# A change to a kernel

A Trainium2 kernel in raw Bass. Each change is traced through the code before it is run; then its result is given, and at the end why.

## The inputs

From the reference program:

~~~python
D_MODEL = 1024
BATCH = 1
SEQ = 256
DEPTH = 1
CHUNK = 64
MIX_WIDTH = D_MODEL
ATT_WIDTH = D_MODEL // 2
HD = 64
N_Q = ATT_WIDTH // HD
N_KV = 2
GROUP = N_Q // N_KV
ML_WIDTH = MIX_WIDTH - ATT_WIDTH
ML_H = 4
ML_D = ML_WIDTH // ML_H
CONV_W = 4
ROPE_THETA = 10000.0
ATT_Q_W = N_Q * HD
ATT_KV_W = N_KV * HD
IN_SIZES = (ATT_Q_W, ATT_KV_W, ATT_KV_W, ML_WIDTH, ML_WIDTH, ML_WIDTH, ML_WIDTH, ML_H, ML_H)
IN_WIDTH = ATT_Q_W + 2 * ATT_KV_W + 4 * ML_WIDTH + 2 * ML_H
N_MEM = 256
MEM_HEADS = 4
MEM_HD = D_MODEL // MEM_HEADS
N_EXPERTS = 32
TOP_K = 4
D_FF = D_MODEL
SWIGLU_LIMIT = 7.0
SWIGLU_ALPHA = 1.702
MOE_BLOCK = 256
DEEPNORM_ALPHA = (2.0 * DEPTH) ** 0.25
DEEPNORM_BETA = (8.0 * DEPTH) ** -0.25
LN_EPS = 1e-5
kernel_name = 'hybrid_swa_mlstm_moe_encoder_layer'
_drawn_inputs = setup_inputs
def setup_inputs(seed: int = 0) -> dict:
    key = jax.random.key(seed)
    ks = iter(jax.random.split(key, 32))
    nrm = lambda shape: jax.random.normal(next(ks), shape, jnp.float32)
    L = DEPTH
    beta = DEEPNORM_BETA
    col_scale = np.concatenate([
        np.ones(ATT_Q_W + ATT_KV_W), np.full(ATT_KV_W, beta),
        np.ones(2 * ML_WIDTH), np.full(ML_WIDTH, beta), np.ones(ML_WIDTH + 2 * ML_H)]).astype(np.float32)
    return {
        'x': nrm((BATCH, SEQ, D_MODEL)),
        'mem': nrm((BATCH, N_MEM, D_MODEL)),
        'w_in': nrm((L, D_MODEL, IN_WIDTH)) * (D_MODEL ** -0.5) * jnp.asarray(col_scale),
        'conv_w': nrm((L, CONV_W, 2 * ML_WIDTH)) * (CONV_W ** -0.5),
        'conv_b': 0.02 * nrm((L, 2 * ML_WIDTH)),
        'attn_sinks': 0.5 * nrm((L, N_Q)),
        'b_igate': 0.1 * nrm((L, ML_H)),
        'b_fgate': jnp.linspace(3.0, 6.0, ML_H)[None, :] + 0.1 * nrm((L, ML_H)),
        'mlstm_norm_w': 1.0 + 0.02 * nrm((L, ML_WIDTH)),
        'w_out': nrm((L, MIX_WIDTH, D_MODEL)) * (MIX_WIDTH ** -0.5) * beta,
        'ln1_g': 1.0 + 0.02 * nrm((L, D_MODEL)),
        'ln1_b': 0.02 * nrm((L, D_MODEL)),
        'w_cq': nrm((L, D_MODEL, D_MODEL)) * (D_MODEL ** -0.5),
        'w_ck': nrm((L, D_MODEL, D_MODEL)) * (D_MODEL ** -0.5),
        'w_cv': nrm((L, D_MODEL, D_MODEL)) * (D_MODEL ** -0.5) * beta,
        'w_co': nrm((L, D_MODEL, D_MODEL)) * (D_MODEL ** -0.5) * beta,
        'ln2_g': 1.0 + 0.02 * nrm((L, D_MODEL)),
        'ln2_b': 0.02 * nrm((L, D_MODEL)),
        'w_router': nrm((L, D_MODEL, N_EXPERTS)) * (D_MODEL ** -0.5),
        'b_router': 0.01 * nrm((L, N_EXPERTS)),
        'w_gu': nrm((L, N_EXPERTS, D_MODEL, 2 * D_FF)) * (D_MODEL ** -0.5) * beta,
        'b_gu': 0.02 * nrm((L, N_EXPERTS, 2 * D_FF)),
        'w_down': nrm((L, N_EXPERTS, D_FF, D_MODEL)) * (D_FF ** -0.5) * beta,
        'b_down': 0.02 * nrm((L, N_EXPERTS, D_MODEL)),
        'ln3_g': 1.0 + 0.02 * nrm((L, D_MODEL)),
        'ln3_b': 0.02 * nrm((L, D_MODEL)),
    }
def setup_inputs(seed=0):
    import zlib
    import numpy as np
    out = dict(_drawn_inputs(seed))
    spreads = {}
    factors = {'conv_b': 8.0,
     'attn_sinks': 56.068,
     'b_igate': 64.0,
     'mlstm_norm_w': 23.522,
     'b_router': 7.414,
     'b_gu': 8.0,
     'b_down': 6.277,
     'ln3_g': 8.03,
     'ln3_b': 7.986}
    for name, (base, spread) in spreads.items():
        noise = np.random.default_rng([zlib.crc32(name.encode()), seed]).standard_normal(out[name].shape)
        drawn = base * np.exp(spread * noise) if base else spread * noise
        out[name] = __import__('jax').numpy.asarray(drawn.astype(out[name].dtype))
    for name, factor in factors.items():
        out[name] = (out[name] * factor).astype(out[name].dtype)
    return out
~~~

## The kernel

This version passes the check below. Parts that the changes do not touch are left out, as marked.

~~~python
from contextlib import ExitStack
import concourse.bass as bass
from concourse import mybir
F32 = mybir.dt.float32
BF16 = mybir.dt.bfloat16
I32 = mybir.dt.int32
U32 = mybir.dt.uint32
ALU = mybir.AluOpType
ACT = mybir.ActivationFunctionType
AX_X = mybir.AxisListType.X
P = 128
D = 1024
SEQ = 256
TT = SEQ // P
KT = D // P
CHUNK = 64
NCHUNK = SEQ // CHUNK
HD = 64
N_Q = 8
N_KV = 2
GROUP = N_Q // N_KV
ML_W = 512
ML_H = 4
CONV_W = 4
N_MEM = 256
MEM_H = 4
MEM_HD = D // MEM_H
N_EXP = 32
TOP_K = 4
D_FF = 1024
LIMIT = 7.0
SWIGLU_ALPHA = 1.702
DEEPNORM_ALPHA = 2.0 ** 0.25
LN_EPS = 1e-5
BIG = 1.0e30
C_AQ, C_AK, C_AV, C_MQ, C_MK, C_MV, C_MO, C_GATE = 0, 512, 640, 768, 1280, 1792, 2304, 2816
SLOTS = 64
MAX_PASSES = N_EXP + (SEQ * TOP_K) // (SLOTS + 1)
EXP_CHUNKS = 6
UNROLL = 3
LOOPS = N_EXP // UNROLL
SLOT = 4096
RING = 9
FRONT_SLOTS = 6
PIECES = ["mq", "mk", "mo", "mv", "akav", "aq", "ck0", "ck1", "wo0", "wo1", "cv0", "cv1", "cq0", "cq1", "co0", "co1"]
RING_ORDER = [6, 7, 4, 5, 0, 1, 2, 3, 8]
E_TRI, E_ROT, E_COS, E_SIN, E_NEG, E_POS, E_PAR = 0, 128, 256, 512, 768, 896, 1024
E_W = 1024 + 8 + 8 + ML_W
L_ID, L_STRICT, L_IOTA, L_ESTRICT, L_EINCL, L_ROWS, L_W = 0, 128, 256, 320, 352, 384, 640
def front_slot(piece):
    n = PIECES.index(piece)
    return n % FRONT_SLOTS, n // FRONT_SLOTS + 1
def layer_program(nc, x, xT, memT, w_in, conv_p, early, early_par, late, w_out, ln_p, w_cq, w_ck, w_cv, w_co,
                  w_router, b_router, w_gu, b_gu, w_down, b_down, out):
    with ExitStack() as ctx:
        def sb(name, shape, dt=F32):
            return ctx.enter_context(nc.sbuf_tensor(name, shape, dt))
        def sem(name):
            return ctx.enter_context(nc.semaphore(name))
        X_W = KT * (CHUNK + SEQ)
        ring = sb("ring", [P, (RING - 1) * SLOT + X_W + 2048])
        xT_sb = ring[:, (RING - 1) * SLOT:(RING - 1) * SLOT + X_W]
        ebuf = ring[:, (RING - 1) * SLOT + X_W:]
        XROWS = RING * SLOT - ((RING - 1) * SLOT + X_W)
        res = sb("res", [P, TT, D])
# ... lines 66 to 68 left out
        qbuf = sb("qbuf", [P, 2048])
# ... lines 70 to 78 left out
        bgu3 = sb("bgu3", [P, 2 * D_FF], BF16)
        sm = sb("sm", [P, 400])
        psum = [ctx.enter_context(nc.psum_tensor(f"bank{i}", [P, 512], F32)) for i in range(8)]
        def slot_words(i):
            return ring[:, i * SLOT:(i + 1) * SLOT]
# ... lines 84 to 110 left out
        ident = late_c[:, L_ID:L_ID + P]
# ... lines 112 to 117 left out
        m0 = memT_sb[:].rearrange("p k t -> p (k t)")
        k0 = memK[:].rearrange("p k t -> p (k t)")
        v0 = memV[:].rearrange("p k t -> p (k t)")
        xg = m0[:, 0:512].rearrange("p (c h s) -> p h c s", c=4, h=2)
        xrows = ebuf[:, XROWS:XROWS + 512]
        eq = m0[:, 512:1024].rearrange("p (t k s) -> p t k s", t=TT, k=TOP_K)
        gq = m0[:, 1024:1536].rearrange("p (t k s) -> p t k s", t=TT, k=TOP_K)
        hot = m0[:, 1536:1664].rearrange("p (t s) -> p t s", t=TT)
        hotg = m0[:, 1664:1920].rearrange("p (t f s) -> p t f s", t=TT, f=2)
        gcl = k0[:, 0:512]
        ucl = k0[:, 512:1024]
        sgm = k0[:, 1024:1536]
        scatT = k0[:, 1536:1792]
        act = v0[:, 0:512]
        actT = v0[:, 512:1024]
        ysb = v0[:, 1024:2048]
        bdown = ebuf[0:N_EXP, 0:D]
        gT = ebuf[0:N_EXP, 1024:1024 + SEQ].rearrange("p (t n) -> p t n", t=TT)
        logits = qbuf[:, 0:64].rearrange("p (t e) -> p t e", t=TT)
# ... lines 137 to 147 left out
        npass = qbuf[:, 840:841]
        first = qbuf[:, 841:842]
        last = qbuf[:, 842:843]
        began = qbuf[:, 843:844]
        steps = qbuf[:, 844:848]
        cumrow = qbuf[:, 848:912]
        osel = qbuf[:, 912:913].bitcast(BF16)[:, 0:1]
        npass_i = qbuf[:, 920:952].bitcast(I32)
# ... lines 156 to 206 left out
        chunk_used = [sem(f"chunk_used{c}") for c in range(EXP_CHUNKS)]
        hot_ready, hotg_ready, gath_done, xg_ready = sem("hot_ready"), sem("hotg_ready"), sem("gath_done"), sem("xg_ready")
        gcl_ready, sgm_ready, act_ready = sem("gcl_ready"), sem("sgm_ready"), sem("act_ready")
        scT_done, scT_ready, aT_done, aT_ready = sem("scT_done"), sem("scT_ready"), sem("aT_done"), sem("aT_ready")
        sums_open, y0_ready, y1_ready, scattered = sem("sums_open"), sem("y0_ready"), sem("y1_ready"), sem("scattered")
        xrows_ready, xgT_done = sem("xrows_ready"), sem("xgT_done")
        num_read, sum_ready, tail_step = sem("num_read"), sem("sum_ready"), sem("tail_step")
        dve_step, act_step, pool_step = sem("dve_step"), sem("act_step"), sem("pool_step")
        stored, final_ready = sem("stored"), sem("final_ready")
        def columns(w, c0, n):
            return w[:, c0:c0 + n].rearrange("(k p) n -> p k n", p=P)
        def slot_view(s, n):
            return slot_words(s)[:, 0:KT * n].rearrange("p (k n) -> p k n", k=KT)
        SOURCE = {"mq": (w_in, C_MQ, 512), "mk": (w_in, C_MK, 512), "mo": (w_in, C_MO, 512), "mv": (w_in, C_MV, 512),
                  "akav": (w_in, C_AK, 256), "aq": (w_in, C_AQ, 512)}
        for nm, w in (("ck", w_ck), ("wo", w_out), ("cv", w_cv), ("cq", w_cq), ("co", w_co)):
            for i in range(2):
                SOURCE[f"{nm}{i}"] = (w, 512 * i, 512)
        gu_rows = w_gu.rearrange("e (c j p) n -> e c p j n", p=P, j=2)
        down_cols = w_down.rearrange("e (k p) (c n) -> e c p k n", p=P, c=2)
        front_loads = [len(range(s, len(PIECES), FRONT_SLOTS)) if s < FRONT_SLOTS else 0 for s in range(RING)]
        UNITS = ["mq", "mk", "mo", "mv", "akav", "aq", "rotq", "rotk", "ck0", "ck1", "hmT", "pv", "wo0", "wo1",
                 "cv0", "cv1", "x1T0", "x1T1", "cq0", "cq1", "oT0", "oT1", "co_t0", "co_t1", "x2T0", "x2T1", "logit"]
        PAIR_COUNT = {u: (i % 2, i // 2 + 1) for i, u in enumerate(UNITS)}
        TAKES = {u: {"mq": 4, "mk": 4, "rotk": 1, "logit": 1}.get(u, 2) for u in UNITS}
        taken = {u: sem(f"taken_{u}") for u in UNITS}
        def unit_banks(u):
            p_ = PAIR_COUNT[u][0]
            return psum[2 * p_], psum[2 * p_ + 1]
        def wait_unit(eng, u):
            eng.wait_ge(pair_ready[PAIR_COUNT[u][0]], PAIR_COUNT[u][1])
        def wait_piece_used(eng, piece):
            wait_unit(eng, "co_t1" if piece in ("co0", "co1") else piece)
        def wait_taken(eng, u):
            eng.wait_ge(taken[u], TAKES[u])
        block = ctx.enter_context(nc.Block())
        @block.sync
        def _(sp):
            sp.dma_start(gate_w[:], columns(w_in, C_GATE, 8)).then_inc(gatew_landed, 16)
            sp.dma_start(xk, xT.rearrange("(k p) t -> p k t", p=P)).then_inc(xT_landed, 16)
            for n, piece in enumerate(PIECES):
                if n >= FRONT_SLOTS:
                    wait_piece_used(sp, PIECES[n - FRONT_SLOTS])
                w, c0, width = SOURCE[piece]
                s, _ = front_slot(piece)
                sp.dma_start(slot_view(s, width), columns(w, c0, width)).then_inc(slot_landed[s], 16)
                if n == 3:
                    sp.dma_start(memT_sb[:], memT.rearrange("(k p) t -> p k t", p=P)).then_inc(memT_landed, 16)
            def load_chunk(e, c, n):
                s = RING_ORDER[n % RING]
                if c < 4:
                    src = gu_rows[e, c] if isinstance(e, int) else gu_rows[bass.ds(e, 1), c].rearrange("o p j n -> (o p) j n")
                    dst = slot_words(s).rearrange("p (j n) -> p j n", j=2)
                else:
                    src = down_cols[e, 5 - c] if isinstance(e, int) else down_cols[bass.ds(e, 1), 5 - c].rearrange("o p k n -> (o p) k n")
                    dst = slot_words(s).rearrange("p (k n) -> p k n", k=KT)
                sp.dma_start(dst, src).then_inc(slot_landed[s], 16)
            for n in range(UNROLL * EXP_CHUNKS):
                s = RING_ORDER[n % RING]
                e, c = divmod(n, EXP_CHUNKS)
                if n < RING:
                    if s < FRONT_SLOTS:
                        wait_piece_used(sp, PIECES[max(i for i in range(len(PIECES)) if i % FRONT_SLOTS == s)])
                    elif s < RING - 1:
                        sp.wait_ge(mixer_done, 1)
                    else:
                        sp.wait_ge(sums_open, 1)
                else:
                    if n == RING:
                        sp.wait_ge(tables_ready, 1)
                    pe_, pc_ = divmod(n - RING, EXP_CHUNKS)
                    sp.wait_ge(chunk_used[pc_], sp.value_load(cum_i[0:1, pe_:pe_ + 1], min_val=1, max_val=MAX_PASSES))
                load_chunk(e, c, n)
            def load_later(e0, chunks):
                before = [divmod(n + UNROLL * EXP_CHUNKS - RING, EXP_CHUNKS) for n in range(chunks)]
                passes_till = {pu: sp.value_load(cum_i[0:1, bass.ds(e0 + (pu - UNROLL), 1)], min_val=1, max_val=MAX_PASSES)
                               for pu in sorted({pu for pu, _ in before})}
                for n, (pu, pc_) in enumerate(before):
                    sp.wait_ge(chunk_used[pc_], passes_till[pu])
                    sp.nop(nofuse=True)
                    load_chunk(e0 + n // EXP_CHUNKS, n % EXP_CHUNKS, n)
            with sp.Fori(1, LOOPS) as it:
                load_later(it * UNROLL, UNROLL * EXP_CHUNKS)
            load_later(LOOPS * UNROLL, (N_EXP % UNROLL) * EXP_CHUNKS)
            for t in range(TT):
                sp.wait_ge(final_ready, t + 1)
                sp.dma_start(out[t * P:(t + 1) * P, :], res[:, t, :]).then_inc(stored, 16)
            sp.wait_ge(stored, 16 * TT)
        @block.gpsimd
        def _(pool):
            steps_done = [0]
            def link(ins):
                steps_done[0] += 1
                ins.then_inc(pool_step, 1)
                pool.wait_ge(pool_step, steps_done[0])
            nc.gpsimd.memset(xT_pad[:, :, 0:CHUNK], 0.0)
            nc.gpsimd.memset(akT[:, 0:CHUNK], 0.0)
            nc.gpsimd.memset(ones[:], 1.0)
            nc.gpsimd.memset(epsc, LN_EPS)
            nc.gpsimd.memset(mv1[:, :, :, P:P + 1], 1.0)
            nc.gpsimd.memset(bgu_raw, 0.0).then_inc(zero_done, 1)
            nc.gpsimd.dma_start(res[:], x.rearrange("(t p) n -> p t n", p=P)).then_inc(x_landed, 16)
            pool.wait_ge(zero_done, 1)
            for i in range(3):
                nc.gpsimd.dma_start(bgu_raw[N_EXP * i:N_EXP * (i + 1), :], b_gu).then_inc(bgu_landed, 16)
            nc.gpsimd.dma_start(router_w[:], w_router.rearrange("(k p) n -> p k n", p=P)).then_inc(router_landed, 16)
            nc.gpsimd.dma_start(brow[:], b_router.rearrange("(o n) -> o n", o=1).to_broadcast([P, N_EXP])).then_inc(router_landed, 16)
            pool.wait_ge(bgu_landed, 48)
            link(nc.gpsimd.tensor_copy(bgu3[:], bgu_raw))
            link(nc.gpsimd.tensor_tensor(bgu_rest, bgu_raw, bgu3[:], ALU.subtract))
            nc.gpsimd.tensor_copy(bgu3[N_EXP:2 * N_EXP, :], bgu_rest[N_EXP:2 * N_EXP, :])
            low = slice(2 * N_EXP, P)
            link(nc.gpsimd.tensor_copy(bgu3[low, :], bgu_rest[low, :]))
            link(nc.gpsimd.tensor_tensor(bgu_raw[low, :], bgu_rest[low, :], bgu3[low, :], ALU.subtract))
            nc.gpsimd.tensor_copy(bgu3[low, :], bgu_raw[low, :]).then_inc(bgu_split, 1)
            pool.wait_ge(mixer_done, 1)
            for i in range(3):
                if i:
                    pool.wait_ge(normed, TT * i)
                nc.gpsimd.dma_start(lnp[:], ln_p[i:i + 1].to_broadcast([P, 2 * D])).then_inc(ln_landed, 16)
                if i == 1:
                    wait_unit(pool, "oT1")
                    nc.gpsimd.dma_start(bdown, b_down).then_inc(bdown_landed, 16)
        @block.tensor
        def _(pe):
            mm = nc.tensor.matmul
            def open_unit(u):
                i = UNITS.index(u)
                if i > 1:
                    wait_taken(pe, UNITS[i - 2])
                return unit_banks(u)
            def close_unit(u, ins):
                ins.then_inc(pair_ready[PAIR_COUNT[u][0]], 1)
            def landed(piece):
                s, n = front_slot(piece)
                pe.wait_ge(slot_landed[s], 16 * n)
                return slot_view(s, SOURCE[piece][2])
            def project_T(u, rhs):
                banks = open_unit(u)
                w = landed(u)
                for m in range(4):
                    for k in range(KT):
                        ins = mm(banks[m // 2][:, (m % 2) * 256:(m % 2) * 256 + 256], w[:, k, m * P:(m + 1) * P], rhs[:, k, :],
                                 start=k == 0, stop=k == KT - 1)
                    if m == 3:
                        close_unit(u, ins)
                return ins
            def project(u, lhs, order=range(KT), late=None):
                banks = open_unit(u)
                w = landed(u)
                for t in range(TT):
                    for n, k in enumerate(order):
                        if late and t == 0 and n == KT // 2:
                            wait_taken(pe, late)
                        ins = mm(banks[t][:], lhs[:, k, t * P:(t + 1) * P], w[:, k, :], start=n == 0, stop=n == KT - 1)
                close_unit(u, ins)
# ... lines 363 to 380 left out
            def v4(b):
                return psum[b][:].rearrange("p (h s) -> p h s", h=ML_H)
# ... lines 383 to 469 left out
            def transpose_rows(u, t, done):
                pe.wait_ge(normed, done + t + 1)
                b = open_unit(u)
                for k in range(KT):
                    ins = nc.tensor.transpose(b[k // 4][:, (k % 4) * P:(k % 4) * P + P], res[:, t, k * P:(k + 1) * P], ident)
                close_unit(u, ins)
# ... lines 476 to 517 left out
            def keep_warm(n):
                for _ in range(n):
                    mm(psum[7][:, 0:SEQ], ident, late_c[:, 0:SEQ], start=True, stop=True)
# ... lines 521 to 542 left out
            mm(psum[4][:, 192:193], e_rows[:, 0], npass[0:N_EXP], start=True, stop=True)
            mm(psum[4][:, 193:194], e_rows[:, 1], npass[0:N_EXP], start=True, stop=True).then_inc(base_ready, 1)
            for t in range(TT):
                ins = nc.tensor.transpose(psum[5][0:N_EXP, t * P:(t + 1) * P], gfull[:, t, :], ident)
# ... lines 547 to 551 left out
            for t in range(TT):
                for d in range(2):
                    ins = mm(psum[2 * t + d][:], gT[:, t, :], bdown[:, d * 512:(d + 1) * 512], start=True, stop=False, skip_group_check=True)
            ins.then_inc(sums_open, 1)
            def gather():
                for t in range(TT):
                    for half in range(2):
                        ins = mm(psum[6][64 * half:64 * half + 64, :], hot[:, t, :], res[:, t, 512 * half:512 * half + 512],
                                 start=t == 0, stop=t == 1, skip_group_check=True)
                ins.then_inc(gath_done, 1)
            def transpose_gathered():
                for c in range(4):
                    ins = nc.tensor.transpose(psum[5][:, c * P:(c + 1) * P], xrows[:, c * P:(c + 1) * P], ident)
                ins.then_inc(xgT_done, 1)
            def scatter(end=False):
                for t in range(TT):
                    for d in range(2):
                        ins = mm(psum[2 * t + d][:], scatT[:, t * P:(t + 1) * P], ysb[:, d * 512:(d + 1) * 512], start=False, stop=end,
                                 skip_group_check=True)
                        if end:
                            ins.then_inc(scattered, 1)
            pe.wait_ge(hot_ready, 1)
            gather()
            pe.wait_ge(gT_read, 1)
            pe.wait_ge(xrows_ready, 1)
            transpose_gathered()
            pe.wait_ge(bgu_split, 1)
# ... lines 579 to 581 left out
            def expert_pass(it, u):
                j = pe.snap(passes, min_val=0, max_val=MAX_PASSES)
                def chunk(c):
                    n = u * EXP_CHUNKS + c
                    s = RING_ORDER[n % RING]
                    turn = n // RING + 1
                    pe.wait_ge(slot_landed[s], it * (16 * UNROLL * EXP_CHUNKS // RING) + 16 * (front_loads[s] + turn))
                    return slot_words(s)
                pe.wait_ge(aT_ready, j + 1)
                pe.wait_ge(hotg_ready, j + 1)
                pe.wait_ge(xg_ready, j + 1)
                sel = osel.to_broadcast([P, SLOTS])
                for b in range(2):
                    for half in range(2):
                        mm(psum[4 + b][64 * half:64 * half + 64, :], sel, bgu3[:, (2 * b + half) * 512:(2 * b + half + 1) * 512],
                           start=True, stop=False, skip_group_check=True)
                for c in range(4):
                    w = chunk(c).rearrange("p (j n) -> p j n", j=2)
                    for kk in range(2):
                        k = 2 * c + kk
                        for b in range(2):
                            for half in range(2):
                                ins = mm(psum[4 + b][64 * half:64 * half + 64, :], xg[:, k // 4, k % 4, :], w[:, kk, (2 * b + half) * 512:(2 * b + half + 1) * 512],
                                         start=False, stop=k == KT - 1, skip_group_check=True)
                    ins.then_inc(chunk_used[c], 1)
                pe.wait_ge(y0_ready, j + 1)
                pe.wait_ge(y1_ready, j + 1)
                pe.wait_ge(scT_ready, j + 1)
                scatter()
                for t in range(TT):
                    ins = nc.tensor.transpose(psum[7][:, t * P:(t + 1) * P], hotg[:, t].rearrange("p f s -> p (f s)"), ident)
                ins.then_inc(scT_done, 1)
                pe.wait_ge(act_ready, j + 1)
                for c in range(4):
                    ins = nc.tensor.transpose(psum[4][:, c * P:(c + 1) * P], act[:, c * P:(c + 1) * P], ident)
                ins.then_inc(aT_done, 1)
                pe.wait_ge(hot_ready, j + 2)
                gather()
                pe.wait_ge(aT_ready, j + 2)
                pe.wait_ge(scT_ready, j + 2)
                for d in (1, 0):
                    wd = chunk(5 - d).rearrange("p (k n) -> p k n", k=KT)
                    if d == 0:
                        pe.wait_ge(xrows_ready, j + 2)
                        transpose_gathered()
                    for c in range(4):
                        for half in range(2):
                            ins = mm(psum[6 + d][64 * half:64 * half + 64, :], actT[:, c * P + half * 64:c * P + half * 64 + 64],
                                     wd[:, 4 * half + c, :], start=c == 0, stop=c == 3, skip_group_check=True)
                    ins.then_inc(chunk_used[5 - d], 1)
                pe.reg_add(passes, passes, 1)
            def all_passes(it, u):
                n_passes = pe.value_load(npass_i[0:1, bass.ds(it * UNROLL + u, 1)], min_val=1, max_val=SEQ // SLOTS)
                with pe.Fori(0, n_passes):
                    expert_pass(it, u)
# ... lines 637 to 639 left out
            for u in range(N_EXP % UNROLL):
                all_passes(LOOPS, u)
            total = pe.snap(passes, min_val=1, max_val=MAX_PASSES)
            pe.wait_ge(y0_ready, total + 1)
            pe.wait_ge(y1_ready, total + 1)
            scatter(end=True)
        @block.scalar
        def _(act_e):
            steps_done = [0]
            af = nc.scalar.activation
            def link(ins):
                steps_done[0] += 1
                ins.then_inc(act_step, 1)
                act_e.wait_ge(act_step, steps_done[0])
            act_e.dma_start(early_c[:, E_PAR:E_W], early_par.rearrange("(o n) -> o n", o=1).to_broadcast([P, E_W - E_PAR])).then_inc(par_landed, 16)
            act_e.dma_start(early_c[:, 0:E_PAR], early).then_inc(early_landed, 16)
            act_e.dma_start(convp[:], conv_p).then_inc(conv_landed, 16)
            act_e.dma_start(late_c[:], late).then_inc(late_landed, 16)
            EXP_LN = "natural_log_exp_and_others"
# ... lines 659 to 681 left out
            def take_T(u, dst, which=(0, 1)):
                wait_unit(act_e, u)
                for i in which:
                    af(dst[:, 2 * i:2 * i + 2, :], unit_banks(u)[i][:].rearrange("p (m t) -> p m t", m=2), ACT.Copy).then_inc(taken[u], 1)
# ... lines 686 to 706 left out
            def take_rows(u, i):
                wait_unit(act_e, u)
                for t in range(TT):
                    af(memV[:, t, 512 * i:512 * i + 512], unit_banks(u)[t][:], ACT.Copy).then_inc(taken[u], 1)
            def rstd(first, t):
                act_e.wait_ge(var_ready, first + t + 1)
                link(af(lnt[:, 8 + t:9 + t], lag[:, t, 1:2], ACT.Ln, bias=epsc))
                af(lrs[:, t:t + 1], lnt[:, 8 + t:9 + t], ACT.Exp, scale=-0.5).then_inc(lnlog_ready, 1)
            def take_transposed(u, t, halves):
                wait_unit(act_e, u)
                for i in halves:
                    af(tT[:, 4 * i:4 * i + 4, t * P:(t + 1) * P], unit_banks(u)[i][:].rearrange("p (k t) -> p k t", k=4), ACT.Copy).then_inc(taken[u], 1)
# ... lines 719 to 742 left out
            for t in range(TT):
                af(eg[:, t, :], top8[:, t, 0:TOP_K], ACT.Exp, bias=rmax[:, t:t + 1], accum_out=rsum[:, t:t + 1]).then_inc(rexp_ready, 1)
            act_e.wait_ge(gT_ready, 1)
            af(gT, psum[5][0:N_EXP, 0:SEQ].rearrange("p (t n) -> p t n", t=TT), ACT.Copy).then_inc(gT_read, 1)
            act_e.wait_ge(gath_done, 1)
            af(xrows, psum[6][:], ACT.Copy).then_inc(xrows_ready, 1)
            act_e.wait_ge(xgT_done, 1)
            af(m0[:, 0:512], psum[5][:], ACT.Copy).then_inc(xg_ready, 1)
            act_e.wait_ge(tables_ready, 1)
            total = act_e.value_load(cum_i[0:1, N_EXP - 1:N_EXP], min_val=1, max_val=MAX_PASSES)
            nc.scalar.preload_act_table(ACT.Sigmoid)
            with act_e.Fori(0, total) as j:
                act_e.wait_ge(gcl_ready, j + 1)
                af(sgm, gcl, ACT.Sigmoid, scale=SWIGLU_ALPHA).then_inc(sgm_ready, 1)
                act_e.wait_ge(scT_done, j + 1)
                af(scatT, psum[7][:, 0:SEQ], ACT.Copy).then_inc(scT_ready, 1)
                act_e.wait_ge(gath_done, j + 2)
                af(xrows, psum[6][:], ACT.Copy).then_inc(xrows_ready, 1)
                act_e.wait_ge(xgT_done, j + 2)
                af(m0[:, 0:512], psum[5][:], ACT.Copy).then_inc(xg_ready, 1)
                act_e.wait_ge(chunk_used[5], j + 1)
                af(ysb[:, 0:512], psum[6][:], ACT.Copy).then_inc(y0_ready, 1)
            nc.scalar.preload_act_table_set(EXP_LN)
            rstd(2 * TT, 0)
            rstd(2 * TT, 1)
        @block.vector
        def _(dve):
            steps_done = [0]
            v = nc.vector
            def link(ins):
                steps_done[0] += 1
                ins.then_inc(dve_step, 1)
                dve.wait_ge(dve_step, steps_done[0])
            def bc(ap, shape):
                return ap.to_broadcast(shape)
# ... lines 778 to 810 left out
            def diagonals(values, ready):
                for t in range(TT):
                    v.tensor_tensor(diag[:, t], idb, bc(values[:, t].rearrange("p (h o) -> p h o", o=1), [P, ML_H, P]), ALU.mult).then_inc(ready, 1)
# ... lines 814 to 844 left out
            def scale_numerators(t):
                for h in range(ML_H):
                    v.tensor_scalar(hm[:, t, h, :], psum[4 + 2 * t + h // 2][:, (h % 2) * 129:(h % 2) * 129 + P], den[:, t, h:h + 1], None,
                                    ALU.mult).then_inc(num_read, 1)
# ... lines 849 to 872 left out
            def newton(y, var, n, tmp):
                link(v.tensor_tensor(tmp, y, y, ALU.mult))
                link(v.scalar_tensor_tensor(out=tmp, in0=var, scalar=epsc, in1=tmp, op0=ALU.add, op1=ALU.mult))
                link(v.tensor_scalar(tmp, tmp, -0.5, 1.5, ALU.mult, ALU.add))
                return v.tensor_tensor(y, y, tmp, ALU.mult)
            def window_softmax(t):
                dve.wait_ge(sco_read, 2 * t + 2)
                if t == 0:
                    link(v.memset(prob[0:CHUNK, 0, :, 0:CHUNK], -BIG))
                link(v.reduce_max(amax[:, t], prob[:, t], AX_X))
                link(v.tensor_tensor(amax[:, t], amax[:, t], sinks, ALU.max))
                v.tensor_tensor(asnk[:, t], sinks, amax[:, t], ALU.subtract)
                v.tensor_tensor(prob[:, t], prob[:, t], bc(amax[:, t].rearrange("p (h o) -> p h o", o=1), [P, N_Q, P]), ALU.subtract).then_inc(pmax_ready, 1)
# ... lines 886 to 906 left out
            def statistics(t):
                for i in range(2):
                    ins = v.bn_stats(lst[:, t, i, :], res[:, t, 512 * i:512 * i + 512])
                link(ins)
                v.bn_aggr(lag[:, t, :], lst[:, t].rearrange("p c s -> p (c s)")).then_inc(var_ready, 1)
            def normalise(t, first, ready):
                dve.wait_ge(ln_landed, 16 * (first // TT + 1))
                dve.wait_ge(var_ready, first + t + 1)
                link(v.scalar_tensor_tensor(out=res[:, t, :], in0=res[:, t, :], scalar=lag[:, t, 0:1], in1=lnp[:, 0:D], op0=ALU.subtract, op1=ALU.mult))
                dve.wait_ge(lnlog_ready, first + t + 1)
                link(newton(lrs[:, t:t + 1], lag[:, t, 1:2], 1, nwt[:, 8 + t:9 + t]))
                v.scalar_tensor_tensor(out=res[:, t, :], in0=res[:, t, :], scalar=lrs[:, t:t + 1], in1=lnp[:, D:2 * D], op0=ALU.mult,
                                       op1=ALU.add).then_inc(ready, 1)
            def add_to_residual(t, i, bank):
                c = slice(512 * i, 512 * i + 512)
                return v.scalar_tensor_tensor(out=res[:, t, c], in0=res[:, t, c], scalar=DEEPNORM_ALPHA, in1=bank[:], op0=ALU.mult, op1=ALU.add)
            def take_transposed(u, t):
                wait_unit(dve, u)
                v.tensor_copy(tT[:, 0:4, t * P:(t + 1) * P], unit_banks(u)[0][:].rearrange("p (k t) -> p k t", k=4)).then_inc(taken[u], 1)
# ... lines 926 to 943 left out
            for h in range(MEM_H):
                dve.wait_ge(cexp_ready, TT * (h + 1))
                j = h * TT
                link(v.reciprocal(csum[:, j:j + 2], csum[:, j:j + 2]))
                v.tensor_tensor(cP[:, h], cP[:, h], bc(csum[:, j:j + 2].rearrange("p (t o) -> p t o", o=1), [P, TT, N_MEM]), ALU.mult).then_inc(cprob_ready, 1)
            for t in range(TT):
                u = f"co_t{t}"
# ... lines 951 to 954 left out
                statistics(t)
                normalise(t, TT, normed)
            take_transposed("x2T1", 1)
            v.memset(ysb[:, 0:512], 0.0).then_inc(y0_ready, 1)
            v.memset(ysb[:, 512:1024], 0.0).then_inc(y1_ready, 1)
            v.memset(scatT, 0.0).then_inc(scT_ready, 1)
            dve.wait_ge(router_landed, 32)
            wait_unit(dve, "logit")
            v.tensor_tensor(logits, unit_banks("logit")[0][:, 0:TT * N_EXP].rearrange("p (t e) -> p t e", t=TT),
                            bc(brow[:].rearrange("p (o e) -> p o e", o=1), [P, TT, N_EXP]), ALU.add).then_inc(taken["logit"], 1)
            wait_taken(dve, "logit")
            for t in range(TT):
                ins = v.max(top8[:, t, :], logits[:, t, :])
            link(ins)
            v.tensor_scalar(rmax, top8[:, :, 0], -1.0, None, ALU.mult).then_inc(rmax_ready, 1)
            for t in range(TT):
                ins = v.max_index(idx8[:, t, :], top8[:, t, :], logits[:, t, :])
# ... lines 972 to 983 left out
                ins = v.reduce_sum(gfull[:, t, :], tmp8[:, 4 * t:4 * t + 4].rearrange("p k e -> p e k"), AX_X)
            link(ins)
            dve.wait_ge(rank_ready, 1)
            for i in range(3):
                ins = v.tensor_scalar(steps[0:N_EXP, i:i + 1], psum[4][0:N_EXP, 64:65], float(SLOTS * (i + 1)), None, ALU.is_gt)
            link(ins)
            link(v.reduce_sum(npass[0:N_EXP], steps[0:N_EXP, 0:3], AX_X))
            v.tensor_scalar(npass[0:N_EXP], npass[0:N_EXP], 1.0, None, ALU.add).then_inc(npass_ready, 1)
            dve.wait_ge(npass_ready, 1)
            dve.wait_ge(base_ready, 1)
# ... lines 994 to 1006 left out
            gqf = gq.rearrange("p t k s -> p (t k) s")
            def mark_tokens(chain):
                chain(v.tensor_tensor(eqf, bc(iota.rearrange("p (o s) -> p o s", o=1), [P, 8, SLOTS]), bc(rel.rearrange("p (j o) -> p j o", o=1), [P, 8, SLOTS]),
                                      ALU.is_equal))
                v.tensor_scalar(rel, rel, -float(SLOTS), None, ALU.add)
                for t in range(TT):
                    ins = v.reduce_sum(hot[:, t, :], eq[:, t].rearrange("p k s -> p s k"), AX_X)
                ins.then_inc(hot_ready, 1)
            def mark_gates(chain):
                chain(v.tensor_tensor(gqf, eqf, bc(gate.rearrange("p (j o) -> p j o", o=1), [P, 8, SLOTS]), ALU.mult))
                for t in range(TT):
                    for f in range(2):
                        v.reduce_sum(hotg[:, t, f, :], gq[:, t].rearrange("p k s -> p s k"), AX_X)
                chain(v.tensor_scalar(began, first, 0.0, None, ALU.is_le))
                v.scalar_tensor_tensor(out=osel, in0=last, scalar=0.0, in1=began, op0=ALU.is_gt, op1=ALU.mult).then_inc(hotg_ready, 1)
                v.tensor_scalar(first, first, -1.0, None, ALU.add)
                chain(v.tensor_scalar(last, last, -1.0, None, ALU.add))
            mark_tokens(link)
            mark_gates(link)
            dve.wait_ge(gT_read, 1)
            v.memset(nwt[:, 14:15], 0.0).then_inc(aT_ready, 1)
            total = dve.value_load(cum_i[0:1, N_EXP - 1:N_EXP], min_val=1, max_val=MAX_PASSES)
            STEPS = 6
            loop_base = steps_done[0]
            with dve.Fori(0, total) as j:
                count = [0]
                def chain(ins):
                    count[0] += 1
                    ins.then_inc(dve_step, 1)
                    dve.wait_ge(dve_step, j * STEPS + (loop_base + count[0]))
                dve.wait_ge(gath_done, j + 1)
                mark_tokens(chain)
                dve.wait_ge(chunk_used[3], j + 1)
                v.tensor_scalar(gcl, psum[4][:], LIMIT, None, ALU.min).then_inc(gcl_ready, 1)
                chain(v.tensor_scalar(ucl, psum[5][:], LIMIT, -LIMIT, ALU.min, ALU.max))
                dve.wait_ge(sgm_ready, j + 1)
                chain(v.tensor_tensor(sgm, sgm, gcl, ALU.mult))
                v.scalar_tensor_tensor(out=act, in0=ucl, scalar=1.0, in1=sgm, op0=ALU.add, op1=ALU.mult).then_inc(act_ready, 1)
                dve.wait_ge(aT_done, j + 1)
                v.tensor_copy(actT, psum[4][:]).then_inc(aT_ready, 1)
                dve.wait_ge(scT_done, j + 1)
                mark_gates(chain)
                dve.wait_ge(chunk_used[4], j + 1)
                v.tensor_copy(ysb[:, 512:1024], psum[7][:]).then_inc(y1_ready, 1)
                assert count[0] == STEPS
            tail = [0]
            def link(ins):
                tail[0] += 1
                ins.then_inc(tail_step, 1)
                dve.wait_ge(tail_step, tail[0])
            for t in range(TT):
                for i in range(2):
                    dve.wait_ge(scattered, 2 * t + i + 1)
                    add_to_residual(t, i, psum[2 * t + i]).then_inc(sum_ready, 1)
                dve.wait_ge(sum_ready, 2 * t + 2)
# ... lines 1062 to 1064 left out
def tables():
# ... lines 1066 to 1091 left out
    late[:N_EXP, L_ROWS:L_ROWS + P] = e[:, None] < np.tile(e, 4)[None, :]
    late[:N_EXP, L_ROWS + P:L_ROWS + 2 * P] = e[:, None] <= np.tile(e, 4)[None, :]
    return early, late
def kernel(x, mem, w_in, conv_w, conv_b, attn_sinks, b_igate, b_fgate, mlstm_norm_w, w_out, ln1_g, ln1_b, w_cq, w_ck, w_cv, w_co,
# ... lines 1096 to 1117 left out
    args = [nc.dram_tensor(n, a.shape, mybir.dt.from_np(a.dtype), kind="ExternalInput").ap() for n, a in arrays.items()]
    args.append(nc.dram_tensor("out", (SEQ, D), F32, kind="ExternalOutput").ap())
# ... lines 1120 to 1123 left out
~~~

## The check

Each version is built for the chip and then run in the instruction-level simulator with its race detector on. The run must end, and the outputs must be finite and agree with the reference within bounds. A version can fail by a data race, a semaphore race, a deadlock, NaN or inf, wrong values, a read of memory that it has not written, or a refusal by the build. The simulator fills memory that was never written with NaN and refuses most reads of bytes that still belong to an earlier tile. The race detector takes semaphore waits and drains, with what follows from them, as order. Queue order serves between TensorE's matmuls and transposes, except in the row-tile case below; on another engine it does not order a compute instruction's write after an earlier compute instruction's read, whatever the distance. It also counts as data races, when nothing orders them, two engines on one PSUM bank and 32-partition quadrant, reads included; two matmuls from different row tiles of one tiling mode into one bank and quadrant; and two Pool instructions in which different Q7 cores both read or both write the same 16 partitions, the cores being counted from each operand's start partition. A wait on an engine's compute instruction covers its earlier compute instructions. Most reads of SBUF or PSUM bytes last written under another tensor's name are refused, padding included.

## Change 1, to the kernel above

~~~diff
--- before.py
+++ after.py
@@ -34,7 +34,9 @@
 LN_EPS = 1e-5
 BIG = 1.0e30
 C_AQ, C_AK, C_AV, C_MQ, C_MK, C_MV, C_MO, C_GATE = 0, 512, 640, 768, 1280, 1792, 2304, 2816
-SLOTS = 64
+SLOTS = 32
+GROUPS = P // SLOTS
+Q = D // GROUPS
 MAX_PASSES = N_EXP + (SEQ * TOP_K) // (SLOTS + 1)
 EXP_CHUNKS = 6
 UNROLL = 3
@@ -118,19 +120,19 @@
         m0 = memT_sb[:].rearrange("p k t -> p (k t)")
         k0 = memK[:].rearrange("p k t -> p (k t)")
         v0 = memV[:].rearrange("p k t -> p (k t)")
-        xg = m0[:, 0:512].rearrange("p (c h s) -> p h c s", c=4, h=2)
-        xrows = ebuf[:, XROWS:XROWS + 512]
-        eq = m0[:, 512:1024].rearrange("p (t k s) -> p t k s", t=TT, k=TOP_K)
-        gq = m0[:, 1024:1536].rearrange("p (t k s) -> p t k s", t=TT, k=TOP_K)
-        hot = m0[:, 1536:1664].rearrange("p (t s) -> p t s", t=TT)
-        hotg = m0[:, 1664:1920].rearrange("p (t f s) -> p t f s", t=TT, f=2)
-        gcl = k0[:, 0:512]
-        ucl = k0[:, 512:1024]
-        sgm = k0[:, 1024:1536]
+        xg = m0[:, 0:256].rearrange("p (b g s) -> p b g s", b=2, g=GROUPS)
+        xrows = ebuf[:, XROWS:XROWS + Q]
+        eq = m0[:, 512:768].rearrange("p (t k s) -> p t k s", t=TT, k=TOP_K)
+        gq = m0[:, 768:1024].rearrange("p (t k s) -> p t k s", t=TT, k=TOP_K)
+        hot = m0[:, 1536:1600].rearrange("p (t s) -> p t s", t=TT)
+        hotg = m0[:, 1664:1728].rearrange("p (t s) -> p t s", t=TT)
+        gcl = k0[:, 0:Q]
+        ucl = k0[:, 512:512 + Q]
+        sgm = k0[:, 1024:1024 + Q]
         scatT = k0[:, 1536:1792]
-        act = v0[:, 0:512]
-        actT = v0[:, 512:1024]
-        ysb = v0[:, 1024:2048]
+        act = v0[:, 0:Q]
+        actT = v0[:, 512:512 + 2 * P].rearrange("p (b g s) -> p b g s", b=2, g=GROUPS)
+        ysb = v0[:, 1024:1536]
         bdown = ebuf[0:N_EXP, 0:D]
         gT = ebuf[0:N_EXP, 1024:1024 + SEQ].rearrange("p (t n) -> p t n", t=TT)
         logits = qbuf[:, 0:64].rearrange("p (t e) -> p t e", t=TT)
@@ -149,7 +151,7 @@
         first = qbuf[:, 841:842]
         last = qbuf[:, 842:843]
         began = qbuf[:, 843:844]
-        steps = qbuf[:, 844:848]
+        steps = qbuf[:, 988:996]
         cumrow = qbuf[:, 848:912]
         osel = qbuf[:, 912:913].bitcast(BF16)[:, 0:1]
         npass_i = qbuf[:, 920:952].bitcast(I32)
@@ -208,7 +210,7 @@
         hot_ready, hotg_ready, gath_done, xg_ready = sem("hot_ready"), sem("hotg_ready"), sem("gath_done"), sem("xg_ready")
         gcl_ready, sgm_ready, act_ready = sem("gcl_ready"), sem("sgm_ready"), sem("act_ready")
         scT_done, scT_ready, aT_done, aT_ready = sem("scT_done"), sem("scT_ready"), sem("aT_done"), sem("aT_ready")
-        sums_open, y0_ready, y1_ready, scattered = sem("sums_open"), sem("y0_ready"), sem("y1_ready"), sem("scattered")
+        sums_open, y_ready, scattered = sem("sums_open"), sem("y_ready"), sem("scattered")
         xrows_ready, xgT_done = sem("xrows_ready"), sem("xgT_done")
         num_read, sum_ready, tail_step = sem("num_read"), sem("sum_ready"), sem("tail_step")
         dve_step, act_step, pool_step = sem("dve_step"), sem("act_step"), sem("pool_step")
@@ -223,7 +225,7 @@
             for i in range(2):
                 SOURCE[f"{nm}{i}"] = (w, 512 * i, 512)
         gu_rows = w_gu.rearrange("e (c j p) n -> e c p j n", p=P, j=2)
-        down_cols = w_down.rearrange("e (k p) (c n) -> e c p k n", p=P, c=2)
+        down_rows = w_down.rearrange("e (c k p) n -> e c p k n", p=P, c=2)
         front_loads = [len(range(s, len(PIECES), FRONT_SLOTS)) if s < FRONT_SLOTS else 0 for s in range(RING)]
         UNITS = ["mq", "mk", "mo", "mv", "akav", "aq", "rotq", "rotk", "ck0", "ck1", "hmT", "pv", "wo0", "wo1",
                  "cv0", "cv1", "x1T0", "x1T1", "cq0", "cq1", "oT0", "oT1", "co_t0", "co_t1", "x2T0", "x2T1", "logit"]
@@ -258,8 +260,8 @@
                     src = gu_rows[e, c] if isinstance(e, int) else gu_rows[bass.ds(e, 1), c].rearrange("o p j n -> (o p) j n")
                     dst = slot_words(s).rearrange("p (j n) -> p j n", j=2)
                 else:
-                    src = down_cols[e, 5 - c] if isinstance(e, int) else down_cols[bass.ds(e, 1), 5 - c].rearrange("o p k n -> (o p) k n")
-                    dst = slot_words(s).rearrange("p (k n) -> p k n", k=KT)
+                    src = down_rows[e, c - 4] if isinstance(e, int) else down_rows[bass.ds(e, 1), c - 4].rearrange("o p k n -> (o p) k n")
+                    dst = slot_words(s).rearrange("p (k n) -> p k n", k=4)
                 sp.dma_start(dst, src).then_inc(slot_landed[s], 16)
             for n in range(UNROLL * EXP_CHUNKS):
                 s = RING_ORDER[n % RING]
@@ -553,20 +555,23 @@
                 for d in range(2):
                     ins = mm(psum[2 * t + d][:], gT[:, t, :], bdown[:, d * 512:(d + 1) * 512], start=True, stop=False, skip_group_check=True)
             ins.then_inc(sums_open, 1)
+            def strip(bank, g):
+                return psum[bank][SLOTS * g:SLOTS * g + SLOTS, :]
             def gather():
                 for t in range(TT):
-                    for half in range(2):
-                        ins = mm(psum[6][64 * half:64 * half + 64, :], hot[:, t, :], res[:, t, 512 * half:512 * half + 512],
+                    for g in range(GROUPS):
+                        ins = mm(strip(6, g)[:, 0:Q], hot[:, t, :], res[:, t, Q * g:Q * g + Q],
                                  start=t == 0, stop=t == 1, skip_group_check=True)
                 ins.then_inc(gath_done, 1)
             def transpose_gathered():
-                for c in range(4):
-                    ins = nc.tensor.transpose(psum[5][:, c * P:(c + 1) * P], xrows[:, c * P:(c + 1) * P], ident)
+                for b in range(2):
+                    ins = nc.tensor.transpose(psum[5][:, b * P:(b + 1) * P], xrows[:, b * P:(b + 1) * P], ident)
                 ins.then_inc(xgT_done, 1)
             def scatter(end=False):
                 for t in range(TT):
                     for d in range(2):
-                        ins = mm(psum[2 * t + d][:], scatT[:, t * P:(t + 1) * P], ysb[:, d * 512:(d + 1) * 512], start=False, stop=end,
+                        r = slice(64 * d, 64 * d + 64)
+                        ins = mm(psum[2 * t + d][:], scatT[r, t * P:(t + 1) * P], ysb[r, :], start=False, stop=end,
                                  skip_group_check=True)
                         if end:
                             ins.then_inc(scattered, 1)
@@ -591,44 +596,44 @@
                 pe.wait_ge(hotg_ready, j + 1)
                 pe.wait_ge(xg_ready, j + 1)
                 sel = osel.to_broadcast([P, SLOTS])
-                for b in range(2):
-                    for half in range(2):
-                        mm(psum[4 + b][64 * half:64 * half + 64, :], sel, bgu3[:, (2 * b + half) * 512:(2 * b + half + 1) * 512],
-                           start=True, stop=False, skip_group_check=True)
+                def gate_and_up(cols, g):
+                    return cols.rearrange("p (h n) -> p h n", h=2)[:, :, Q * g:Q * g + Q]
+                def hidden(g):
+                    return strip(4, g).rearrange("p (h n) -> p h n", h=2)
+                for g in range(GROUPS):
+                    mm(hidden(g), sel, gate_and_up(bgu3[:], g), start=True, stop=False, skip_group_check=True)
                 for c in range(4):
                     w = chunk(c).rearrange("p (j n) -> p j n", j=2)
                     for kk in range(2):
-                        k = 2 * c + kk
-                        for b in range(2):
-                            for half in range(2):
-                                ins = mm(psum[4 + b][64 * half:64 * half + 64, :], xg[:, k // 4, k % 4, :], w[:, kk, (2 * b + half) * 512:(2 * b + half + 1) * 512],
-                                         start=False, stop=k == KT - 1, skip_group_check=True)
+                        for g in range(GROUPS):
+                            ins = mm(hidden(g), xg[:, kk, c, :], gate_and_up(w[:, kk, :], g), start=False, stop=2 * c + kk == KT - 1,
+                                     skip_group_check=True)
                     ins.then_inc(chunk_used[c], 1)
-                pe.wait_ge(y0_ready, j + 1)
-                pe.wait_ge(y1_ready, j + 1)
+                pe.wait_ge(y_ready, j + 1)
                 pe.wait_ge(scT_ready, j + 1)
                 scatter()
                 for t in range(TT):
-                    ins = nc.tensor.transpose(psum[7][:, t * P:(t + 1) * P], hotg[:, t].rearrange("p f s -> p (f s)"), ident)
+                    ins = nc.tensor.transpose(psum[7][:, t * P:(t + 1) * P], hotg[:, t:t + 1, :].to_broadcast([P, GROUPS, SLOTS]), ident)
                 ins.then_inc(scT_done, 1)
                 pe.wait_ge(act_ready, j + 1)
-                for c in range(4):
-                    ins = nc.tensor.transpose(psum[4][:, c * P:(c + 1) * P], act[:, c * P:(c + 1) * P], ident)
+                for b in range(2):
+                    ins = nc.tensor.transpose(psum[4][:, b * P:(b + 1) * P], act[:, b * P:(b + 1) * P], ident)
                 ins.then_inc(aT_done, 1)
                 pe.wait_ge(hot_ready, j + 2)
                 gather()
                 pe.wait_ge(aT_ready, j + 2)
                 pe.wait_ge(scT_ready, j + 2)
-                for d in (1, 0):
-                    wd = chunk(5 - d).rearrange("p (k n) -> p k n", k=KT)
-                    if d == 0:
+                for c in range(2):
+                    wd = chunk(4 + c).rearrange("p (g b n) -> p g b n", g=2, b=2)
+                    if c == 1:
                         pe.wait_ge(xrows_ready, j + 2)
                         transpose_gathered()
-                    for c in range(4):
-                        for half in range(2):
-                            ins = mm(psum[6 + d][64 * half:64 * half + 64, :], actT[:, c * P + half * 64:c * P + half * 64 + 64],
-                                     wd[:, 4 * half + c, :], start=c == 0, stop=c == 3, skip_group_check=True)
-                    ins.then_inc(chunk_used[5 - d], 1)
+                    for gg in range(2):
+                        for d in range(2):
+                            for b in range(2):
+                                ins = mm(strip(7, 2 * d + b), actT[:, b, 2 * c + gg, :], wd[:, gg, b, 512 * d:512 * d + 512],
+                                         start=c == 0 and gg == 0, stop=c == 1 and gg == 1, skip_group_check=True)
+                    ins.then_inc(chunk_used[4 + c], 1)
                 pe.reg_add(passes, passes, 1)
             def all_passes(it, u):
                 n_passes = pe.value_load(npass_i[0:1, bass.ds(it * UNROLL + u, 1)], min_val=1, max_val=SEQ // SLOTS)
@@ -640,8 +645,8 @@
             for u in range(N_EXP % UNROLL):
                 all_passes(LOOPS, u)
             total = pe.snap(passes, min_val=1, max_val=MAX_PASSES)
-            pe.wait_ge(y0_ready, total + 1)
-            pe.wait_ge(y1_ready, total + 1)
+            pe.wait_ge(y_ready, total + 1)
+            pe.wait_ge(scT_ready, total + 1)
             scatter(end=True)
         @block.scalar
         def _(act_e):
@@ -745,9 +750,9 @@
             act_e.wait_ge(gT_ready, 1)
             af(gT, psum[5][0:N_EXP, 0:SEQ].rearrange("p (t n) -> p t n", t=TT), ACT.Copy).then_inc(gT_read, 1)
             act_e.wait_ge(gath_done, 1)
-            af(xrows, psum[6][:], ACT.Copy).then_inc(xrows_ready, 1)
+            af(xrows, psum[6][:, 0:Q], ACT.Copy).then_inc(xrows_ready, 1)
             act_e.wait_ge(xgT_done, 1)
-            af(m0[:, 0:512], psum[5][:], ACT.Copy).then_inc(xg_ready, 1)
+            af(m0[:, 0:2 * P], psum[5][:, 0:2 * P], ACT.Copy).then_inc(xg_ready, 1)
             act_e.wait_ge(tables_ready, 1)
             total = act_e.value_load(cum_i[0:1, N_EXP - 1:N_EXP], min_val=1, max_val=MAX_PASSES)
             nc.scalar.preload_act_table(ACT.Sigmoid)
@@ -757,11 +762,11 @@
                 act_e.wait_ge(scT_done, j + 1)
                 af(scatT, psum[7][:, 0:SEQ], ACT.Copy).then_inc(scT_ready, 1)
                 act_e.wait_ge(gath_done, j + 2)
-                af(xrows, psum[6][:], ACT.Copy).then_inc(xrows_ready, 1)
+                af(xrows, psum[6][:, 0:Q], ACT.Copy).then_inc(xrows_ready, 1)
                 act_e.wait_ge(xgT_done, j + 2)
-                af(m0[:, 0:512], psum[5][:], ACT.Copy).then_inc(xg_ready, 1)
+                af(m0[:, 0:2 * P], psum[5][:, 0:2 * P], ACT.Copy).then_inc(xg_ready, 1)
                 act_e.wait_ge(chunk_used[5], j + 1)
-                af(ysb[:, 0:512], psum[6][:], ACT.Copy).then_inc(y0_ready, 1)
+                af(ysb, psum[7][:], ACT.Copy).then_inc(y_ready, 1)
             nc.scalar.preload_act_table_set(EXP_LN)
             rstd(2 * TT, 0)
             rstd(2 * TT, 1)
@@ -955,8 +960,7 @@
                 statistics(t)
                 normalise(t, TT, normed)
             take_transposed("x2T1", 1)
-            v.memset(ysb[:, 0:512], 0.0).then_inc(y0_ready, 1)
-            v.memset(ysb[:, 512:1024], 0.0).then_inc(y1_ready, 1)
+            v.memset(ysb, 0.0).then_inc(y_ready, 1)
             v.memset(scatT, 0.0).then_inc(scT_ready, 1)
             dve.wait_ge(router_landed, 32)
             wait_unit(dve, "logit")
@@ -984,10 +988,10 @@
                 ins = v.reduce_sum(gfull[:, t, :], tmp8[:, 4 * t:4 * t + 4].rearrange("p k e -> p e k"), AX_X)
             link(ins)
             dve.wait_ge(rank_ready, 1)
-            for i in range(3):
+            for i in range(SEQ // SLOTS - 1):
                 ins = v.tensor_scalar(steps[0:N_EXP, i:i + 1], psum[4][0:N_EXP, 64:65], float(SLOTS * (i + 1)), None, ALU.is_gt)
             link(ins)
-            link(v.reduce_sum(npass[0:N_EXP], steps[0:N_EXP, 0:3], AX_X))
+            link(v.reduce_sum(npass[0:N_EXP], steps[0:N_EXP, 0:SEQ // SLOTS - 1], AX_X))
             v.tensor_scalar(npass[0:N_EXP], npass[0:N_EXP], 1.0, None, ALU.add).then_inc(npass_ready, 1)
             dve.wait_ge(npass_ready, 1)
             dve.wait_ge(base_ready, 1)
@@ -1015,8 +1019,7 @@
             def mark_gates(chain):
                 chain(v.tensor_tensor(gqf, eqf, bc(gate.rearrange("p (j o) -> p j o", o=1), [P, 8, SLOTS]), ALU.mult))
                 for t in range(TT):
-                    for f in range(2):
-                        v.reduce_sum(hotg[:, t, f, :], gq[:, t].rearrange("p k s -> p s k"), AX_X)
+                    v.reduce_sum(hotg[:, t, :], gq[:, t].rearrange("p k s -> p s k"), AX_X)
                 chain(v.tensor_scalar(began, first, 0.0, None, ALU.is_le))
                 v.scalar_tensor_tensor(out=osel, in0=last, scalar=0.0, in1=began, op0=ALU.is_gt, op1=ALU.mult).then_inc(hotg_ready, 1)
                 v.tensor_scalar(first, first, -1.0, None, ALU.add)
@@ -1037,17 +1040,15 @@
                 dve.wait_ge(gath_done, j + 1)
                 mark_tokens(chain)
                 dve.wait_ge(chunk_used[3], j + 1)
-                v.tensor_scalar(gcl, psum[4][:], LIMIT, None, ALU.min).then_inc(gcl_ready, 1)
-                chain(v.tensor_scalar(ucl, psum[5][:], LIMIT, -LIMIT, ALU.min, ALU.max))
+                v.tensor_scalar(gcl, psum[4][:, 0:Q], LIMIT, None, ALU.min).then_inc(gcl_ready, 1)
+                chain(v.tensor_scalar(ucl, psum[4][:, Q:2 * Q], LIMIT, -LIMIT, ALU.min, ALU.max))
                 dve.wait_ge(sgm_ready, j + 1)
                 chain(v.tensor_tensor(sgm, sgm, gcl, ALU.mult))
                 v.scalar_tensor_tensor(out=act, in0=ucl, scalar=1.0, in1=sgm, op0=ALU.add, op1=ALU.mult).then_inc(act_ready, 1)
                 dve.wait_ge(aT_done, j + 1)
-                v.tensor_copy(actT, psum[4][:]).then_inc(aT_ready, 1)
+                v.tensor_copy(actT, psum[4][:, 0:2 * P].rearrange("p (b g s) -> p b g s", b=2, g=GROUPS)).then_inc(aT_ready, 1)
                 dve.wait_ge(scT_done, j + 1)
                 mark_gates(chain)
-                dve.wait_ge(chunk_used[4], j + 1)
-                v.tensor_copy(ysb[:, 512:1024], psum[7][:]).then_inc(y1_ready, 1)
                 assert count[0] == STEPS
             tail = [0]
             def link(ins):
~~~

### Trace

1. Hunks in order.
 - Constants: `SLOTS = 32`, so `GROUPS` = 4 and `Q` = 256; `MAX_PASSES` becomes 32 + 1024//33 = 63.
 - Views: `xg`, `xrows`, `eq`, `gq`, `hot`, `hotg`, `gcl`, `ucl`, `sgm`, `act`, `actT`, `ysb` shrink. `steps` moves to `qbuf` 988:996.
 - Semaphores: `y0_ready` and `y1_ready` become `y_ready`.
 - Loads: `down_rows` replaces `down_cols` for chunks 4 and 5.
 - PE: four 32-partition strips in banks 6, 4 and 7. `scatter` contracts 64 rows per half. `hotg` is transposed through a broadcast. The final wait adds `scT_ready`.
 - ACT: narrower copies, and `ysb` comes whole from bank 7.
 - DVE: one `ysb` memset, seven `steps` compares, one `hotg` reduce per t, gate and up both from bank 4, y1 copy and its wait gone.

2. Pass counts. With n tokens, `steps` tests n > 32, 64, ..., 224, seven columns, within the eight of `steps`. At n = 256 the sum is 7, plus 1 is 8, equal to `max_val=SEQ // SLOTS`. An expert with k extra passes needs at least 32k+1 tokens, so extras stay strictly below 1024/32 = 32. The total is at most 63, which is `MAX_PASSES`. The bounds hold.

3. Does `steps` at 988:996 overlap a live view of `qbuf`? `npass_i` ends at 952. The views declared in the left-out lines are unseen, and so are the `iota` slice and the base computation. These cannot be judged from print. The printed arithmetic of `began` and `last` counts passes, not slots, so it is independent of `SLOTS`.

4. Gather values. Strip g of bank 6 holds `res` columns 256g to 256g+255 for 32 slots, on partitions 32g+s. Transpose b puts column 128b+p at bank 5 partition p, free b*128+32g+s. ACT copies 256 columns into `xg[p, b, g, s]`. Chunk c, kk carries weight row 256c+128kk+p from `(c j p)`; the operand is `xg[:, kk, c, :]`, model column 256c+128kk+p. They match for c = 0, a middle 2 and the last 3.

5. Hidden values. `gate_and_up(..., g)` has shape [P,2,256], with steps 1024 and 1. Output `hidden(g)` is [32,2,256], 512 fp32, one bank. Gate is in 0:256 and up in 256:512, as DVE reads with `0:Q` and `Q:2*Q`. Each strip gets one `start=True` from the bias, then eight accumulating matmuls. The Trainium skill's PSUM page makes the zero region bank × written quadrant, so strip 3's start leaves strips 0 to 2 alone.

6. Down values. `act` at partition 32g+s, column 128b+p is hidden unit 256g+128b+p. After the transpose it is `actT[p, b, g, s]`. `down_rows` chunk c, index k = 2gg+b, is row 512c+256gg+128b+p. The operand `actT[:, b, 2*c+gg, :]` is unit 256(2c+gg)+128b+p, the same. Strip 2d+b accumulates c, gg = (0,0),(0,1),(1,0),(1,1), with start on the first. So partitions 0:64 hold two partial sums for output half 0, and 64:128 two for half 1.

7. Scatter values. The broadcast transpose makes row 32g+s of `scatT` the gate row of slot s for all four g. The contraction over `r` adds both b partials for half d. `ysb[r, :]` is [64,512] and out is [128,512], the right sums.

8. Is the broadcast transpose operand legal? It is [P,4,32] with steps 0 and 1, against a 128-column output. The passing `sel` is already a zero-step stationary operand, and step/count pairs permit three dims. Whether the transpose builder insists on a two-dimensional input is not shown. That remains a risk, not a finding.

9. Do row tiles collide? Scatter d=0 uses rows 0:64 and banks 0, 2; d=1 uses rows 64:128 and banks 1, 3. No bank ever sees both 64-row tiles, in any pass or in the final scatter. The opening `gT` matmuls contract 32 rows into all four banks. Before the first scatter PE meets `pe.wait_ge(xrows_ready, 1)`, whose ACT copy followed `gath_done`, from a PE instruction later than those. So they are complete.

10. The tail counts `scattered` per matmul across alternating row tiles. Could increment 1 come from d=1? The skill's TensorE page says matmuls end in program order even when concurrent in different tiles. The check also says a wait on an instruction covers earlier ones, so `2 * t + i + 1` names the intended bank.

11. Bank 7 order. Pass 0: `y_ready` ≥ 1 from the memset; hotg transposes; ACT copies and raises `scT_ready` to 2; PE waits j+2 = 2 before down writes. `chunk_used[5]` = 1 lets ACT read bank 7; `y_ready` becomes 2. Pass 1 waits `y_ready` ≥ 2 before scatter and before its transposes. In the last pass `total + 1` is met by memset plus `total` copies. `ysb` is overwritten only after `chunk_used[5]`, later on PE than the scatter reading it. No second engine reads bank 7.

12. Banks 4, 5, 6. Bank 4: act transposes follow `act_ready`, later on DVE than both reads; the next bias follows `aT_ready` ≥ j+1. Bank 5 is no longer an up bank; its ACT read is covered by `xg_ready` ≥ j+1 before the next transposes. Bank 6: gather j+2 overwrites after `xrows_ready` ≥ j+1, waited at the previous transpose. All ordered.

13. Which orders went with the removed DVE wait on `chunk_used[4]`? Next-trip writes: `eq` and `hot` follow `gath_done` ≥ j+2, and earlier DVE readers are covered by the final `chain` on `last`. `gcl`: ACT's read is covered by `sgm_ready`. `ucl`: its unchained reader precedes the `mark_gates` chains. `act`: PE's read is covered by `aT_done`. `actT`: prior down reads precede the next `aT_done`. `hotg` and `osel` follow `scT_done`. Nothing depended on the removed wait.

14. `STEPS`: one chain in `mark_tokens`, `ucl`, `sgm`, three in `mark_gates`, six in all, so the assert holds. The removed copy was unchained. SP still counts `chunk_used[4]`, incremented once per pass with c = 0.

15. Unwritten reads: `xrows` reads all four strips' 256 columns; `ysb` is memset whole and bank 7 is full; `scatT` is memset over 256 columns. All written first. View sizes stay inside their old regions.

16. Weighing: no printed line leads to a fault. The riskiest new access is the two-row-tile scatter into banks 0 to 3, closed by `psum[2 * t + d]` pairing each bank with one `r`. Residual doubt lies in the 3-D transpose operand and the unseen `qbuf` neighbours and `iota` width. The version is expected to pass.

Verdict before the run: it passes the check (chance of passing: 77 in 100).

### Result

The version was refused by the build.

~~~text
AssertionError: matmul: the stationary operand (lhsT) lowers to [[2048, 128], [0, 4], [1, 32]], which must be a [K, M] pattern with exactly one free dimension (got 3 dims including the partition dim); slice or rearrange lhsT so its free dims merge (the compiler back end: "RHS AP can only have one free dimension")
  line 332, in layer_program: @block.tensor
  line 644, in _: all_passes(it, u)
  line 641, in all_passes: expert_pass(it, u)
  line 616, in expert_pass: ins = nc.tensor.transpose(psum[7][:, t * P:(t + 1) * P], hotg[:, t:t + 1, :].to_broadcast([P, GROUPS, SLOTS]), ident)
~~~

## Trying a fix

The message refuses the stationary operand of the transpose at line 616. Its pattern is `[[2048, 128], [0, 4], [1, 32]]`: 128 partitions of the 2048-word row under `m0`, then four repeats at step 0, then 32 slots. Steps 0 and 1 cannot merge, so two free dims remain where one is allowed. Change 1 set this off by storing one copy in `hotg` and broadcasting it in the transpose. Step 8 of the trace left this as a risk; its comparison with `sel` fails because `sel` has a single free dim. A repair can give 128 contiguous columns per t, four copies of 32. Writing the copies in `mark_gates`, as the passing kernel did with two, supplies that without another matmul or semaphore. The other printed stationary slices each have one free dim.

~~~diff
--- before.py
+++ after.py
@@ -126,5 +126,5 @@
         gq = m0[:, 768:1024].rearrange("p (t k s) -> p t k s", t=TT, k=TOP_K)
         hot = m0[:, 1536:1600].rearrange("p (t s) -> p t s", t=TT)
-        hotg = m0[:, 1664:1728].rearrange("p (t s) -> p t s", t=TT)
+        hotg = m0[:, 1664:1920].rearrange("p (t g s) -> p t g s", t=TT, g=GROUPS)
         gcl = k0[:, 0:Q]
         ucl = k0[:, 512:512 + Q]
@@ -614,5 +614,5 @@
                 scatter()
                 for t in range(TT):
-                    ins = nc.tensor.transpose(psum[7][:, t * P:(t + 1) * P], hotg[:, t:t + 1, :].to_broadcast([P, GROUPS, SLOTS]), ident)
+                    ins = nc.tensor.transpose(psum[7][:, t * P:(t + 1) * P], hotg[:, t].rearrange("p g s -> p (g s)"), ident)
                 ins.then_inc(scT_done, 1)
                 pe.wait_ge(act_ready, j + 1)
@@ -1020,5 +1020,6 @@
                 chain(v.tensor_tensor(gqf, eqf, bc(gate.rearrange("p (j o) -> p j o", o=1), [P, 8, SLOTS]), ALU.mult))
                 for t in range(TT):
-                    v.reduce_sum(hotg[:, t, :], gq[:, t].rearrange("p k s -> p s k"), AX_X)
+                    for g in range(GROUPS):
+                        v.reduce_sum(hotg[:, t, g, :], gq[:, t].rearrange("p k s -> p s k"), AX_X)
                 chain(v.tensor_scalar(began, first, 0.0, None, ALU.is_le))
                 v.scalar_tensor_tensor(out=osel, in0=last, scalar=0.0, in1=began, op0=ALU.is_gt, op1=ALU.mult).then_inc(hotg_ready, 1)
~~~

The operand becomes 128 adjacent words, one free dim. The view takes 2 * 4 * 32 = 256 words, exactly the old 1664:1920, and all are written before `hotg_ready`. The added reduces are unchained, so `STEPS` stays 6. The refusal stopped the build inside the PE block, so the scatter over two row tiles, the vector block, the unseen `iota` width and the neighbours of `steps` are still untested. They are the remaining risk, judged smaller than the case for passing. Chance of passing: 80 in 100.

The patched version passed the check.

The pass confirms that the merged operand builds and that the patched version meets the bounds in simulation; the patched version was not run on a chip. The patch cures the fault the build named and adds no wait. It gives up the one-copy `hotg`: `mark_gates` now issues eight reduces into `hotg` a pass, where the change had two. The rest of the change stays. No other printed place needs the same mend.

## Why change 1 failed

The builder allows the stationary operand one free dim, a rule stated in its own message. Two free dims, each of count above 1, merge only if the outer step equals the inner count times the inner step, which a broadcast over a real dim does not give. Before the change, `hotg` held its two copies side by side, so flattening `p f s` gave 128 columns of step 1.

On a chip. The build refuses this version, so no program exists and nothing reaches a chip.

The trace in hindsight. Step 8 reached the right line and went wrong there. It argued that "The passing `sel` is already a zero-step stationary operand, and step/count pairs permit three dims." `sel` shows that step 0 is allowed, not that two free dims are, and the step/count pairs describe operands in general, not the stationary one. Legality was left as "a risk, not a finding", and step 16 forecast a pass.

The printed code hinted at the rule: the old line stored the copies and flattened them, while the patterns from `gate_and_up` stand on the moving side. Step 16 named the scatter as riskiest, although the trace had argued that access through and had left step 8 unproved.

Step 15 closes with "View sizes stay inside their old regions", which is false for two views: `gq` moves from `m0` 1024:1536 to 768:1024, part of the old `eq`, and `steps` moves from `qbuf` 844:848 to 988:996. Neither move caused the refusal, and the patched version keeps both and passes.

To carry over. When a change feeds a matmul or transpose a broadcast or multi-dimensional view as its stationary operand, write out its step/count pairs and check that the free dims merge into one; a zero-step dim over a real dim does not merge, though a single zero-step free dim, as in `sel`, is accepted.
